# A change to a kernel

A Trainium2 kernel in raw Bass. Each change is traced through the code before it is run; then its result is given, and at the end why.

## The inputs

From the reference program:

~~~python
D_MODEL = 1024
BATCH = 1
SEQ = 128
DEPTH = 1
DEC_BATCH = 1
DEC_SEQ = 256
PAST_LEN = 128
GRID_W = 64
ATTN_HEADS = 8
KV_HEADS = 2
HEAD_DIM = 64
ATTN_WIDTH = ATTN_HEADS * HEAD_DIM
KV_WIDTH = KV_HEADS * HEAD_DIM
ROPE_THETA = 10000.0
Q_BLOCK = 128
GLA_HEADS = 4
GLA_DK = 64
GLA_DV = 128
GLA_K_WIDTH = GLA_HEADS * GLA_DK
GLA_V_WIDTH = GLA_HEADS * GLA_DV
GLA_GATE_RANK = 16
GLA_TAU = 16.0
GLA_CHUNK = 64
N_BRANCHES = 2
IN_WIDTHS = (ATTN_WIDTH, KV_WIDTH, KV_WIDTH, GLA_K_WIDTH, GLA_K_WIDTH, GLA_V_WIDTH, GLA_V_WIDTH,
             2 * GLA_GATE_RANK, N_BRANCHES * D_MODEL)
IN_TOTAL = (ATTN_WIDTH + 2 * KV_WIDTH + 2 * GLA_K_WIDTH + 2 * GLA_V_WIDTH
            + 2 * GLA_GATE_RANK + N_BRANCHES * D_MODEL)
N_GROUPS = 4
EXPERTS_PER_GROUP = 8
N_EXPERTS = N_GROUPS * EXPERTS_PER_GROUP
D_EXPERT = 256
TOP_K_INNER = 2
DEEPNORM_ALPHA = (2.0 * DEPTH) ** 0.25
DEEPNORM_BETA = (8.0 * DEPTH) ** -0.25
LN_EPS = 1e-6
RMS_EPS = 1e-6
~~~

The reference program's inputs, by name, type and shape:

~~~text
x_prompt: float32 [1, 128, 1024]
x_sample: float32 [1, 256, 1024]
cache_k: float32 [1, 1, 128, 2, 64]
cache_v: float32 [1, 1, 128, 2, 64]
state_gla_fwd: float32 [1, 1, 4, 64, 128]
state_gla_bwd: float32 [1, 1, 4, 64, 128]
c: float32 [1, 1024]
c_ctx: float32 [1024]
w_ada: float32 [1, 1024, 6144]
b_ada: float32 [1, 6144]
w_in: float32 [1, 1024, 4384]
q_norm: float32 [1, 64]
k_norm: float32 [1, 64]
gla_w_gate: float32 [1, 2, 16, 256]
gla_b_gate: float32 [1, 2, 256]
gla_norm: float32 [1, 128]
w_br_attn: float32 [1, 512, 1024]
w_br_gla: float32 [1, 512, 1024]
w_out: float32 [1, 1024, 1024]
ln1_g: float32 [1, 1024]
ln1_b: float32 [1, 1024]
router_group_w: float32 [1, 1024, 4]
router_group_b: float32 [1, 4]
router_expert_w: float32 [1, 1024, 32]
router_expert_b: float32 [1, 32]
exp_w_gate: float32 [1, 32, 1024, 256]
exp_w_up: float32 [1, 32, 1024, 256]
exp_w_down: float32 [1, 32, 256, 1024]
ln2_g: float32 [1, 1024]
ln2_b: float32 [1, 1024]
~~~

## The kernel

This version passes the check below. Parts that the changes do not touch are left out, as marked.

~~~python
import numpy as np
from contextlib import ExitStack
import concourse.bass as bass
from concourse import mybir
fp32 = mybir.dt.float32
u32 = mybir.dt.uint32
ALU = mybir.AluOpType
ACT = mybir.ActivationFunctionType
AX = mybir.AxisListType
P = 128
D = 1024
KT = D // P
N_LAT, N_CTX, N_PAST = 256, 128, 128
LAT_TILES, TILES = N_LAT // P, (N_LAT + N_CTX) // P
CTX = TILES - 1
TOKENS = TILES * P
HALF = 512
HEADS, KV, HD = 8, 2, 64
GH, DK, DV = 4, 64, 128
PAIRS = GH // 2
CHUNK = 64
# ... lines 22 to 34 left out
KVL = 2 * KV * HD + 2 * RANK
# ... lines 36 to 48 left out
def constants():
# ... lines 50 to 54 left out
    same = (s // CHUNK) == (t // CHUNK)
# ... lines 56 to 62 left out
    rows = np.arange(P)
# ... lines 64 to 94 left out
FIRST_MG = 5 * TILES
# ... lines 96 to 127 left out
AFTER[8].insert(0, ("rows", 0))
AFTER[14].append(("rows", 1))
for _j, _i in ((14, 2), (17, 0), (20, 1)):
    AFTER[_j] += [("gout2", _i)]
    AFTER[_j + 1] += [("gout3", _i)]
SIG_JOB = FIRST_MG + 12
SIG_BULK = (slice(0, 4), slice(8, 12), slice(4, 8), slice(12, 13))
# ... lines 135 to 140 stand in the diff
        self.at = dict(known or {})
        for n, job in enumerate(jobs):
            b = ring[n % len(ring)]
            self.at[job] = (banks[b], full[b], read[b], uses[b])
            uses[b] += 1
    def bank(self, *job):
        return self.at[job][0]
    def claim(self, pe, *job):
        bank, _, read, k = self.at[job]
        if k:
            pe.wait_ge(read, k)
        return bank
    def filled(self, ins, *job):
        ins.then_inc(self.at[job][1], 1)
    def wait_full(self, eng, *job):
        bank, full, _, k = self.at[job]
        eng.wait_ge(full, k + 1)
        return bank
    def was_read(self, ins, *job):
        ins.then_inc(self.at[job][2], 1)
    def wait_read(self, eng, *job):
        eng.wait_ge(self.at[job][2], self.at[job][3] + 1)
# ... lines 163 to 167 left out
    for kind, ring in zip(HALVED, ((4, 5, 6), (3, 0, 1))):
# ... lines 169 to 172 left out
    for kind, a in STEPS:
# ... lines 174 to 183 left out
        elif kind in ("lr", "z", "kT", "qT", "gT", "pT", "score", "rows"):
# ... lines 185 to 195 left out
def program(nc, T):
    ctx = ExitStack()
    with ctx:
        def sb(name, shape, dt=fp32):
            return ctx.enter_context(nc.sbuf_tensor(name, shape, dt))
        def sem(name):
            return ctx.enter_context(nc.semaphore(name))
# ... lines 203 to 225 left out
        decay = sb("decay", [P, TILES, 8])
# ... lines 227 to 234 left out
        at = [0]
        def carve(*shape):
            n = int(np.prod(shape))
            a = X[:, at[0]:at[0] + n]
            at[0] += n
            assert at[0] <= 24576
            names = [f"x{k}" for k in range(len(shape))]
            if len(shape) > 1:
                a = a.rearrange(f"p ({' '.join(names)}) -> p {' '.join(names)}",
                                **dict(zip(names[1:], shape[1:])))
            return a
        q = carve(TILES, HALF)
        kvl = carve(TILES, KVL)
        gqk = carve(TILES, 2, GH * DK)
        vg = carve(TILES, HALF)
        rg = carve(TILES, HALF)
        logg = carve(TILES, 2, GH * DK)
# ... lines 252 to 262 stand in the diff
        kTl = carve(N_LAT + N_PAST)
        kTc = carve(N_CTX)
        kc = carve(KV * HD)
        vc = carve(KV * HD)
        Pr = carve(4, 3 * P)
# ... lines 268 to 331 left out
        both = sb("both", [P, TILES, NE])
# ... lines 333 to 356 left out
        banks = [ctx.enter_context(nc.psum_tensor(f"bank{i}", [P, HALF], fp32)) for i in range(8)]
# ... lines 358 to 361 left out
        main = Banks((0, 1), banks, full, read, main_jobs(), uses, first.at)
        side = Banks((2, 7, 3), banks, full, read, side_jobs(), uses, first.at)
        outb = [banks[4], banks[5], banks[6]]
        gub = [banks[5], banks[2]]
        acc = [[banks[0], banks[3]], [banks[4], banks[7]], [banks[5], banks[2]]]
# ... lines 367 to 373 stand in the diff
            "settled mod_stored mod_in gate2_in slots_done round_done weights_asked weights_full "
            "w_step cleared zeros_y tok_in sel_ready alpha_ready acc_full gate_in up_in ctx_added").split()}
# ... lines 376 to 388 left out
        O = {n: sem(f"over_{n}") for n in (
# ... lines 390 to 421 left out
        def pick(src, e):
            a = src[:, e:e + 1] if isinstance(e, int) else src[:, bass.ds(e, 1)]
            names = "a b c d"[0:2 * (len(a.shape) - 2) - 1]
# ... lines 425 to 435 left out
        @block.sync
        def _(sp):
# ... lines 438 to 444 stand in the diff
                sp.dma_start(rbias[:, 0:GROUPS], T["router_group_b"].to_broadcast([P, GROUPS])).then_inc(S["params_in"], 16)
                sp.dma_start(rbias[:, GROUPS:GROUPS + NE], T["router_expert_b"].to_broadcast([P, NE]))\
# ... lines 447 to 451 left out
                for d in range(2):
                    sp.dma_start(wgate2[d * RANK:(d + 1) * RANK, d * GH * DK:(d + 1) * GH * DK], T["gla_w_gate"][0, d])\
                        .then_inc(S["small_in"], 16)
                sp.dma_start(kc, T["cache_k"][0, 0].rearrange("t k d -> t (k d)")).then_inc(S["small_in"], 16)
# ... lines 456 to 462 stand in the diff
            for i in range(TILES):
                src = T["x_sample"][0, i * P:(i + 1) * P, :] if i < LAT_TILES else T["x_prompt"][0]
# ... lines 465 to 468 left out
            def load_half(kind, g, landed):
                buf = W[:, WJ[kind, 0] % 2, :]
                ks = slice(4 * g, 4 * g + 4)
# ... lines 472 to 478 left out
            for j, (kind, n) in enumerate(WEIGHTS):
# ... lines 480 to 499 left out
                else:
                    w = buf.rearrange("p (m k n) -> p m k n", m=2, k=4)
                    cols = slice(n * HALF, (n + 1) * HALF)
                    for kv, src in enumerate(T["w_br_attn"][0].rearrange("(a k p) n -> a p k n", a=KV, p=HD)):
                        sp.dma_start(w[kv * HD:(kv + 1) * HD, 0], src[:, :, cols]).then_inc(w_in[j % 2], 16)
                    sp.dma_start(w[:, 1], T["w_br_gla"][0].rearrange("(k p) n -> p k n", p=P)[:, :, cols])\
                        .then_inc(w_in[j % 2], 16)
            sp.wait_ge(S["att_ready"], TILES)
# ... lines 508 to 526 left out
            sp.wait_ge(S["h2_ready"], TILES)
# ... lines 528 to 568 left out
                    sp.dma_start(T["o_prompt"][0][:, 0:HALF], fin(i, 0)[:, 0:HALF]).then_inc(S["out_done"], 16)
            sp.wait_ge(S["out_done"], 16 * (TILES + 1))
        @block.gpsimd
# ... lines 572 to 578 stand in the diff
            asked = [0]
            def power(n):
                asked[0] += 1
                pool.wait_ge(S["pow_asked"], asked[0])
# ... lines 583 to 586 left out
            for kind, a in STEPS:
                if kind == "kprep":
                    power(KV)
                elif kind == "qprep":
                    power(HEADS)
# ... lines 592 to 599 stand in the diff
                            .then_inc(S["at_masked"], 1)
                elif kind == "chainC" and a == 1:
                    side.wait_read(pool, "uC", 1, 0)
                    side.wait_read(pool, "uC", 1, 1)
# ... lines 604 to 610 stand in the diff
                        .then_inc(S["ctx_out"], 16)
                    pool.dma_start(T["o_v"][0, 0].rearrange("t k d -> t (k d)"), kvl[:, CTX, KV * HD:2 * KV * HD])\
                        .then_inc(S["ctx_out"], 16)
            for i in range(TILES):
                power(1)
                power(1)
                pool.wait_ge(S["h2_ready"], i + 1)
# ... lines 618 to 678 left out
            nc.gpsimd.tensor_tensor(fin(CTX, 0), fin(CTX, 0), fin(CTX, 1), ALU.add).then_inc(S["ctx_added"], 1)
# ... lines 680 to 682 left out
        def _(dve):
# ... lines 684 to 686 left out
            def step(ins):
                steps[0] += 1
                ins.then_inc(S["dve_step"], 1)
                dve.wait_ge(S["dve_step"], steps[0])
# ... lines 691 to 695 left out
            def ask_power(out, in_, scale, shift):
                powers[0] += 1
                V.tensor_scalar(out, in_, scale, shift, ALU.mult, ALU.add).then_inc(S["pow_asked"], 1)
# ... lines 699 to 764 left out
            def modulate(g):
                bank = side.wait_full(dve, "modc", g)
                mc = bank[:, 0:4 * KT].rearrange("p (k s) -> p k s", s=2)
                ks = slice(4 * g, 4 * g + 4)
                step(V.tensor_copy(modc[:, ks, :], mc[:, ks, :]))
                ks = slice(KT + 4 * g, KT + 4 * g + 4)
                ins = V.tensor_scalar_add(modc[:, ks, :], mc[:, ks, :], 1.0)
                side.was_read(ins, "modc", g)
                side.wait_read(dve, "modc", g)
                for i in range(TILES):
                    side.wait_read(dve, "xT", i, g)
                    for k in range(4 * g, 4 * g + 4):
                        ins = V.tensor_scalar(hT[:, i, k, :], hT[:, i, k, :], modc[:, KT + k, stream(i):stream(i) + 1],
                                              modc[:, k, stream(i):stream(i) + 1], ALU.mult, ALU.add)
# ... lines 779 to 783 left out
            modulate(0)
            modulation(1)
# ... lines 786 to 794 stand in the diff
                elif kind == "rows":
                    bank = side.wait_full(dve, "rows", a)
                    for r in range(4):
                        rows = slice(32 * r, 32 * r + 2)
                        ins = V.tensor_scalar_add(part[rows, 3, :], bank[rows, :], float((4 * a + 4 + r) // 2 == 4))
                    side.was_read(ins, "rows", a)
                elif kind == "kprep":
                    main.wait_read(dve, "proj", "kvl", 0, a)
# ... lines 803 to 809 left out
                elif kind == "qprep":
                    main.wait_read(dve, "proj", "q", 0, a)
# ... lines 812 to 816 left out
                    tell(V.tensor_copy(q[:, a, :].rearrange("p (j k d) -> p k j d", k=KV, d=HD),
                                       t1.rearrange("p (k j d) -> p k j d", k=KV, d=HD)), "q_ready")
                elif kind == "z":
                    bank = side.wait_full(dve, "z", a)
                    z = logg[:, a].rearrange("p d n -> p (d n)")
                    ins = V.tensor_tensor(z, bank[:, :], zbias[:, :], ALU.add)
                    side.was_read(ins, "z", a)
# ... lines 824 to 829 left out
                elif kind == "cum":
                    ex = [E[:, j] for j in range(3)]
                    side.wait_read(dve, "rest", a)
                    if a:
                        side.wait_full(dve, "kgT", a - 1)
                    qk = gqk[:, a]
                    wide = [qk[:, j, :].unsqueeze(1).to_broadcast([P, 2, GH * DK]) for j in range(2)]
                    V.scalar_tensor_tensor(qkt[:, 0], wide[0], DK ** -0.5, ex[0], ALU.mult, ALU.mult)
                    V.tensor_tensor(qkt[:, 1], wide[1], ex[1], ALU.mult)
# ... lines 839 to 850 stand in the diff
                    if lat and a == 3:
                        continue
                    if lat and a == 0:
                        dve.wait_ge(S["states_in"], 16 * 4)
                    for d in range(2):
# ... lines 856 to 871 stand in the diff
                    bank = side.wait_full(dve, "kT", a)
                    at_ = (2 if a == 3 else a) * P
                    side.was_read(V.tensor_copy(kTc if a == 2 else kTl[:, at_:at_ + P], bank[:, 0:P]), "kT", a)
                elif kind == "gout":
                    dve.wait_ge(S["gla_full"], 1 if a == 2 else 2)
                    tell(V.tensor_copy(og, outb[a][:, :]), "gla_read")
                    step(V.tensor_tensor(tg, og, og, ALU.mult))
                    step(V.tensor_reduce(ss[:, 0:GH], per_head(tg, GH), AX.X, ALU.add))
                    ask_power(ss[:, 0:GH], ss[:, 0:GH], 1.0 / DV, EPS)
                elif kind == "gout2":
                    dve.wait_ge(S["pow_done"], powers[0])
                    step(V.tensor_tensor(per_head(og, GH), per_head(og, GH),
                                         rstd[:, 0:GH].unsqueeze(2).to_broadcast([P, GH, DV]), ALU.mult))
# ... lines 885 to 895 stand in the diff
                    w = 3 * P if i < LAT_TILES else P
                    bank = side.wait_full(dve, "score", a)
                    if a >= 3:
                        side.wait_read(dve, "score", a - 3)
                    V.tensor_reduce(negmax[:, a % 3:a % 3 + 1], bank[:, 0:w], AX.X, ALU.max, negate=True)\
                        .then_inc(S["negmax_ready"], 1)
                    if a % 2 == 1:
                        for n in (a - 1, a):
                            hn = HEAD_JOBS[n][1]
                            side.wait_read(dve, "score", n)
                            step(V.reciprocal(rden[:, i, hn:hn + 1], rowsum[:, i, hn:hn + 1]))
                            V.tensor_scalar(Pr[:, n % 4, 0:w], Pr[:, n % 4, 0:w], rden[:, i, hn:hn + 1], None, ALU.mult)\
                                .then_inc(S["p_ready"], 1)
                elif kind == "pT":
# ... lines 910 to 912 left out
                    if a >= 4:
                        dve.wait_ge(S["pv_done"], a // 2 - 1)
# ... lines 915 to 918 left out
            for c in range(KT):
                dve.wait_ge(S["mg_sig"], SIG_READY[c])
# ... lines 921 to 927 left out
                tell(V.tensor_tensor(mT[:, :, c, :], by_tile[0], by_tile[1], ALU.add), "merged_ready")
            for i in range(TILES):
                for n in range(2):
                    cols = slice(n * HALF, (n + 1) * HALF)
# ... lines 932 to 940 left out
                dve.wait_ge(S["ln1_in"], 32)
# ... lines 942 to 991 left out
            def tables(r):
# ... lines 993 to 998 left out
                rows, back, ready = (gidx, sidx, S["idx_ready"]) if isinstance(r, int) else (gidxo, sidxo, O["idx_ready"])
                V.tensor_copy(rows[:, :], banks[4][:, NE:2 * NE]).then_inc(ready, 1)
                V.tensor_copy(back[:, :], banks[4][:, 0:NE]).then_inc(ready, 1)
                V.tensor_scalar(rkj, rkj, -float(SLOT_ROWS), None, ALU.add).then_inc(S["table_step"], 1)
# ... lines 1003 to 1005 left out
            def row_weights(r):
                lat, ctx = (wl, wc) if isinstance(r, int) else (wlo, wco)
# ... lines 1008 to 1011 left out
                V.tensor_tensor(lat[:, :], banks[4][:, 2 * NE:3 * NE], ctx[:, :], ALU.subtract).then_inc(S["w_step"], 1)
# ... lines 1013 to 1047 left out
            def add_pair(i):
                dve.wait_ge(fin_in[i], 32)
                V.tensor_tensor(fin(i, 0), fin(i, 0), fin(i, 1), ALU.add).then_inc(S["added"], 1)
# ... lines 1051 to 1095 left out
            for i in range(TILES):
# ... lines 1097 to 1103 left out
                for h in range(2):
                    cols = slice(h * HALF, (h + 1) * HALF)
# ... lines 1106 to 1112 left out
                for h in range(2):
                    cols = slice(h * HALF, (h + 1) * HALF)
# ... lines 1115 to 1117 left out
        def _(act):
            A_ = nc.scalar.activation
# ... lines 1120 to 1134 left out
            A_(conde[:, :, :], cond[:, :, :], ACT.Exp, scale=-1.0).then_inc(S["cond_exp"], 1)
            def x_columns(i):
                for g in range(2):
                    bank = side.wait_full(act, "xT", i, g)
                    side.was_read(A_(hT[:, i, 4 * g:4 * g + 4, :].rearrange("p k t -> p (k t)"), bank[:, :], ACT.Copy),
# ... lines 1140 to 1149 left out
            def evict_projection(j):
                kind, n, i = PROJ[j]
                bank = main.wait_full(act, "proj", kind, n, i)
# ... lines 1153 to 1159 stand in the diff
                    act.sem_inc(S["mg_sig"], 1)
            for j, (kind, n, i) in enumerate(PROJ):
                evict_projection(j)
                for what, a in AFTER[j]:
                    if what == "lr":
                        bank = side.wait_full(act, "lr", a)
                        side.was_read(A_(lrT[:, a * P:(a + 1) * P], bank[0:2 * RANK, 0:P], ACT.Copy), "lr", a)
                    elif what == "z":
                        act.wait_ge(S["z_ready"], a + 1)
                        zz = kl[:, a].rearrange("p d n -> p (d n)")
                        A_(zz, zz, ACT.Exp).then_inc(S["lexp"], 1)
                        act.wait_ge(S["lexp"], 2 * a + 1)
                        A_(zz, zz, ACT.Ln, bias=1.0).then_inc(S["lexp"], 1)
                    elif what == "cum":
                        if a:
                            act.wait_ge(S["qk_decayed"], a)
                        bank = side.wait_full(act, "cum", a)
                        flat = [E[:, j2].rearrange("p d n -> p (d n)") for j2 in range(3)]
                        A_(flat[0], bank[:, :], ACT.Exp)
                        side.was_read(A_(flat[1], bank[:, :], ACT.Exp, scale=-1.0), "cum", a)
                        bank = side.wait_full(act, "rest", a)
                        side.was_read(A_(flat[2], bank[:, :], ACT.Exp), "rest", a)
                        bank = side.wait_full(act, "decay", a)
# ... lines 1183 to 1207 stand in the diff
                    elif what == "score":
                        ti, h = HEAD_JOBS[a]
                        w = 3 * P if ti < LAT_TILES else P
                        act.wait_ge(S["negmax_ready"], a + 1)
# ... lines 1212 to 1214 left out
                        ins = A_(Pr[:, a % 4, 0:w], bank[:, 0:w], ACT.Exp, bias=negmax[:, a % 3:a % 3 + 1],
                                 accum_out=rowsum[:, ti, h:h + 1])
                        side.was_read(ins, "score", a)
                    elif what == "aout":
                        act.wait_ge(S["pv_done"], PAIRED * ATT_ORDER[a])
                        A_(attnT[:, a].rearrange("p k t -> p (k t)"), outb[a][:, :], ACT.Copy).then_inc(S["att_ready"], 1)
                if j == SIG_JOB:
                    for m in (j - 1, j):
                        main.wait_read(act, "proj", *PROJ[m])
                    for done in SIG_BULK:
                        m = mgs[:, done, :]
                        A_(m, m, ACT.Sigmoid).then_inc(S["mg_sig"], 1)
                for what, a in AFTER[j]:
                    if what == "rows":
                        side.wait_read(act, "rows", a)
# ... lines 1230 to 1241 left out
            act.wait_ge(S["pv_done"], len(HEAD_JOBS) // 2)
            act.wait_ge(S["gated"], TILES)
# ... lines 1244 to 1257 left out
            act.wait_ge(S["merged_ready"], KT)
            for j in range(2):
                act.dma_start(ln1(j), (T["ln1_g"], T["ln1_b"])[j].to_broadcast([P, D])).then_inc(S["ln1_in"], 16)
# ... lines 1261 to 1265 left out
            act.wait_ge(S["h2_ready"], TILES)
# ... lines 1267 to 1269 left out
            A_(gtmp[:, :, :], gtmp[:, :, :], ACT.Exp).then_inc(S["exp_done"], 1)
            act.wait_ge(S["exp_asked"], 2)
            A_(rv[:, 3, :], rv[:, 3, :], ACT.Exp).then_inc(S["exp_done"], 1)
            def tokens(b, done):
                A_(xTe[:, b].rearrange("p k n -> p (k n)"), banks[0][:, :], ACT.Copy).then_inc(done, 1)
            def experts(r):
                with act.Fori(0, NE) as it:
# ... lines 1277 to 1279 left out
                    A_(xTo, banks[0][:, :], ACT.Copy).then_inc(O["xTe_ready"], 1)
                    act.wait_ge(O["gu_full"], n + 1)
                    settle(act)
                    A_(sgo, banks[5][:, 0:P], ACT.Silu).then_inc(O["silu_ready"], 1)
            act.wait_ge(S["xTe_full"], 1)
            tokens(0, S["xTe_ready"])
            for n in range(NE):
# ... lines 1287 to 1289 left out
                A_(sg, gub[n % 2][:, 0:P], ACT.Silu).then_inc(S["silu_ready"], 1)
# ... lines 1291 to 1298 left out
        def _(pe):
            mm, tp = nc.tensor.matmul, nc.tensor.transpose
# ... lines 1301 to 1306 left out
            def modulation(n):
# ... lines 1308 to 1315 left out
                for g in range(2):
# ... lines 1317 to 1322 left out
                    for j in range(4):
                        ins = mm(bank[32 * j:32 * j + 32, :], csil[:, 4 * g + j, :], wg[:, j, :], start=g == 0, stop=g == 1,
                                 skip_group_check=True)
# ... lines 1326 to 1335 left out
            def keep_busy(count):
                for _ in range(count):
                    mm(banks[6][:, :], ident, cst[:, 0:HALF], start=True, stop=True)
# ... lines 1339 to 1346 left out
            def project_half(kind, i, g):
# ... lines 1348 to 1354 left out
                cols = KVL if kind == "kvl" else HALF
# ... lines 1356 to 1358 left out
                if g:
                    main.filled(ins, "proj", kind, 0, i)
                    if i == TILES - 1:
                        main.wait_full(pe, "proj", kind, 0, i)
# ... lines 1363 to 1386 left out
            def project(kind, n, i):
# ... lines 1388 to 1393 left out
                if i == TILES - 1:
                    main.wait_full(pe, "proj", kind, n, i)
                    used(pe.nop(), kind, n)
            def project_gate(n, c):
# ... lines 1398 to 1402 left out
                if c == MGC - 1:
                    main.wait_full(pe, "proj", "mg", n, c)
                    used(pe.nop(), "mg", n)
            def intra(a):
                pe.wait_ge(S["at_masked"], 2 * a + 2)
                if a == 0:
                    main.wait_read(pe, "proj", "vg", 0, TILES - 1)
                for d in range(2):
                    for h in range(GH):
                        ins = mm(outb[a][:, h * DV:(h + 1) * DV], A[:, d, h, :], vg[:, a, h * DV:(h + 1) * DV],
                                 start=d == 0 and h == 0, stop=False, skip_group_check=True)
                ins.then_inc(S["intra_done"], 1)
            def chain(lat, a):
                St, name = (Sl, "uL") if lat else (Sc, "uC")
                where = []
                for d in range(2):
                    c = a if d == 0 else (3 if lat else 1) - a
                    where.append((c // 2, c % 2) if lat else (CTX, c))
                if lat and a == 0:
                    pe.wait_ge(S["states_in"], 64)
                if a:
                    for d in range(2):
# ... lines 1425 to 1433 stand in the diff
                if lat and a == 3:
                    return
                for d, (tile, c) in enumerate(where):
                    bank = side.claim(pe, name, a, d)
                    for pr in range(PAIRS):
# ... lines 1439 to 1445 stand in the diff
            def four(job, src):
                bank = side.claim(pe, *job)
                for j in range(4):
                    ins = tp(bank[:, j * P:(j + 1) * P], src(j), ident)
                side.filled(ins, *job)
            gla_order = {2: 1, 0: 2, 1: 3}
            for j, (kind, n, i) in enumerate(PROJ):
# ... lines 1453 to 1458 left out
                for what, a in AFTER[j]:
                    if what == "ada":
                        modulation(a)
                    elif what == "rows":
                        bank = side.claim(pe, "rows", a)
                        for r in range(4):
                            main.wait_read(pe, "ada", 4 * a + 4 + r)
                            ins = mm(bank[32 * r:32 * r + 2, :], const("selcol"), part[:, r, :], start=True, stop=True,
                                     skip_group_check=True)
                        side.filled(ins, "rows", a)
                    elif what == "lr":
                        if a == 0:
                            pe.wait_ge(S["small_in"], 16 * 5)
                        main.wait_read(pe, "proj", "kvl", 0, a)
                        bank = side.claim(pe, "lr", a)
                        side.filled(tp(bank[0:2 * RANK, 0:P], kvl[:, a, 2 * KV * HD:KVL], ident), "lr", a)
                    elif what == "z":
                        side.wait_read(pe, "lr", a)
                        bank = side.claim(pe, "z", a)
# ... lines 1478 to 1483 stand in the diff
                            for d, x_ in enumerate("fb"):
                                ins = mm(bank[:, d * GH * DK:(d + 1) * GH * DK], const(f"{m}_{x_}"), logg[:, a, d, :],
                                         start=True, stop=True)
                            side.filled(ins, job, a)
                        bank = side.claim(pe, "decay", a)
                        for d in range(2):
                            for pr in range(PAIRS):
                                c = 4 * d + 2 * pr
                                ins = mm(bank[:, c:c + 2], logg[:, a, d, pr * P:(pr + 1) * P], const("chunks"),
                                         start=True, stop=True)
                        side.filled(ins, "decay", a)
                    elif what == "tr":
                        pe.wait_ge(S["qk_decayed"], a + 1)
                        for job, m in (("qgT", 0), ("kgT", 1)):
                            four((job, a), lambda jj: qkt[:, m, jj // 2, (jj % 2) * P:(jj % 2 + 1) * P])
# ... lines 1499 to 1511 stand in the diff
                        chain(what == "chainL", a)
                    elif what == "kT":
                        if a < TILES:
                            pe.wait_ge(S["kprepped"], a + 1)
                        bank = side.claim(pe, "kT", a)
                        side.filled(tp(bank[:, 0:P], kvl[:, a, 0:KV * HD] if a < TILES else kc, ident), "kT", a)
                    elif what == "qT":
                        pe.wait_ge(S["q_ready"], a + 1)
                        four(("qT", a), lambda jj: q[:, a, jj * P:(jj + 1) * P])
                    elif what == "gT":
                        pe.wait_ge(S["gated"], gla_order[a])
                        four(("gT", a), lambda jj: rg[:, a, jj * P:(jj + 1) * P])
                    elif what == "score":
# ... lines 1525 to 1529 left out
                        bank = side.claim(pe, "score", a)
# ... lines 1531 to 1534 left out
                    elif what == "pT":
                        ti, h = HEAD_JOBS[a]
                        pe.wait_ge(S["p_ready"], a + 1)
# ... lines 1538 to 1541 left out
                    elif what == "pv":
# ... lines 1543 to 1548 left out
                        for c, v in enumerate(vals):
                            for kv in range(KV):
                                rows = slice(kv * HD, (kv + 1) * HD)
# ... lines 1552 to 1554 left out
                        ins.then_inc(S["pv_done"], 1)
            for c in range(KT):
                w = weights("br", c // 4).rearrange("p (m k n) -> p m k n", m=2, k=4)
                if c == 0:
                    pe.wait_ge(S["att_ready"], TILES)
# ... lines 1560 to 1570 left out
            for i in range(TILES):
                for n in range(2):
# ... lines 1573 to 1575 left out
                    for k in range(KT):
                        pe.wait_ge(S["merged_ready"], k + 1)
                        ins = mm(bank[:, :], mT[:, i, k, :], w[:, k, :], start=k == 0, stop=k == KT - 1)
                    main.filled(ins, "wo", n, i)
            def second_transposes(i):
                pe.wait_ge(S["h2_ready"], i + 1)
# ... lines 1582 to 1600 left out
            for i in range(1, TILES):
                ins = mm(bank[:, i * NE:TILES * NE], const("ones"), flat[:, 0:(TILES - i) * NE], start=False, stop=True,
                         skip_group_check=True)
# ... lines 1604 to 1621 left out
            def weight_table():
                for j in range(TOPK * TILES):
                    ins = mm(banks[4][:, 2 * NE:3 * NE], Rk[j], idrw[:, j], start=j == 0, stop=j == TOPK * TILES - 1,
                             skip_group_check=True)
# ... lines 1626 to 1631 left out
            def last_gate_up(bank, x_, w, done):
                wg, wu = ebuf[w][0]
                for landed, a, b, wx in ((S["gate_in"], 0, P, wg), (S["up_in"], P, 2 * P, wu)):
                    pe.wait_ge(landed, 16)
                    for k in range(KT):
                        h, c = k // 4, k % 4
                        for hh in range(2):
                            ins = mm(bank[hh * 64:hh * 64 + 64, a:b], x_[:, c, h * 64:h * 64 + 64],
                                     wx[:, k, hh::2], start=k == 0 and a == 0, stop=k == KT - 1,
                                     skip_group_check=True)
                ins.then_inc(done, 1)
            def gate_up(bank, x_, w, done):
                wg, wu = ebuf[w][0]
                for k in range(KT):
# ... lines 1646 to 1651 left out
                    for a, b, rhs in parts:
                        for hh in range(2):
                            ins = mm(bank[hh * 64:hh * 64 + 64, a:b], x_[:, c, h * 64:h * 64 + 64],
                                     rhs(hh), start=k == 0 and a == 0, stop=k == KT - 1,
                                     skip_group_check=True)
                ins.then_inc(done, 1)
            def down(wd, done, hT_=None):
                hT_ = hidT if hT_ is None else hT_
                for hh in range(2):
                    for o in range(2):
                        ins = mm(banks[6][o * 64:o * 64 + 64, :], hT_[:, hh * 64:hh * 64 + 64],
                                 wd[hh][:, o * HALF:(o + 1) * HALF], start=hh == 0, stop=hh == 1,
                                 skip_group_check=True)
# ... lines 1665 to 1689 left out
            def residual(i, h):
                mm(acc[i][h][:, :], alphaI, x1(i)[:, h * HALF:(h + 1) * HALF], start=True, stop=False,
                   skip_group_check=True)
# ... lines 1693 to 1760 left out
            for i in range(TILES):
# ... lines 1762 to 1770 left out
                for h in range(2):
                    mm(acc[i][h][:, :], ident, fin(i, 0)[:, h * HALF:(h + 1) * HALF], start=False, stop=False,
                       skip_group_check=True)
# ... lines 1774 to 1791 left out
    for n, shape in _OUTS:
# ... lines 1793 to 1796 left out
~~~

## The check

Each version is built for the chip and then run in the instruction-level simulator with its race detector on. The run must end, and the outputs must be finite and agree with the reference within bounds. A version can fail by a data race, a semaphore race, a deadlock, NaN or inf, wrong values, a read of memory that it has not written, or a refusal by the build. The simulator fills memory that was never written with NaN and refuses most reads of bytes that still belong to an earlier tile.

## Change 1, to the kernel above

~~~diff
--- before.py
+++ after.py
@@ -135,6 +135,7 @@
 SIG_READY = [2] * 4 + [4, 5, 6, 7]
 STEPS = [x for j in range(len(PROJ)) for x in AFTER[j]]
 FILL_START = 6
+FILL_CUM = (1, 0, 0)
 FILL_NORM, FILL_ROUTER, FILL_RANK, FILL_GATHER = 4, 5, 2, 4
 class Banks:
     def __init__(self, ring, banks, full, read, jobs, uses, known=None):
@@ -252,11 +253,11 @@
         E = carve(3, 2, GH * DK)
         qkt = carve(2, 2, GH * DK)
         kl = carve(TILES, 2, GH * DK)
-        qgT = carve(TILES, 4, P)
-        kgz = carve(4, 2, P)
+        Sl = carve(2, PAIRS, DV)
+        Sc = carve(2, PAIRS, DV)
+        qgz = carve(TILES, 2, 4, P)
+        kg = carve(2, 4, P)
         A = carve(2, GH, P)
-        Sl = carve(2, PAIRS, 2 * DV)
-        Sc = carve(2, PAIRS, 2 * DV)
         og = carve(HALF)
         tg = carve(HALF)
         qT = carve(TILES, 4, P)
@@ -367,7 +368,7 @@
         S = {n: sem(n) for n in (
             "consts_in cond_in params_in states_in zeros_set cond_exp cond_silu x_normed pow_asked "
             "pow_done dve_step small_in kprepped qk_decayed at_masked intra_done gla_full gla_read "
-            "negmax_ready q_ready pv_done gout_exp att_ready p_ready gated merged_ready mg_sig ln1_in h2_ready "
+            "negmax_ready q_ready pv_done att_ready p_ready gated merged_ready mg_sig ln1_in h2_ready "
             "h2_stored exp_asked exp_done ln2_in both_ready rank_ready zeros_g lexp logg_ready "
             "onehot_ready tables_full idx_ready xTe_full xTe_ready gu_full silu_ready hid_ready hT_full "
             "hT_ready y_full y_ready moe_done ctx_out out_ready out_done table_step z_ready added "
@@ -438,7 +439,7 @@
             sp.dma_start(cst[:, :], T["consts"][:, 0:NCONST]).then_inc(S["consts_in"], 16)
             def small_loads():
                 sp.wait_ge(S["zeros_set"], 5)
-                sp.wait_ge(S["zeros_g"], 5)
+                sp.wait_ge(S["zeros_g"], 3)
                 for dst, src in ((qnorm, T["q_norm"]), (knorm, T["k_norm"]), (gnorm, T["gla_norm"]),
                                  (zbias, T["gla_b_gate"].rearrange("a j n -> a (j n)"))):
                     sp.dma_start(dst[:, :], src.to_broadcast([P, dst.shape[1]])).then_inc(S["params_in"], 16)
@@ -456,7 +457,7 @@
                 sp.dma_start(vc, T["cache_v"][0, 0].rearrange("t k d -> t (k d)")).then_inc(S["small_in"], 16)
                 for d, src in enumerate((T["state_gla_fwd"], T["state_gla_bwd"])):
                     for hh in range(2):
-                        sp.dma_start(Sl[hh * DK:(hh + 1) * DK, d, :, hh * DV:(hh + 1) * DV],
+                        sp.dma_start(Sl[hh * DK:(hh + 1) * DK, d],
                                       src[0, 0].rearrange("(a b) d e -> b d a e", b=2)[hh]).then_inc(S["states_in"], 16)
             wi = T["w_in"][0].rearrange("(k p) n -> p k n", p=P)
             wa = T["w_ada"][0].rearrange("(p k) n -> p k n", k=KT)
@@ -572,7 +573,7 @@
         def _(pool):
             for a in (csil[:, :, :], abias[:, :, :], og, tg, wgate2[0:2 * RANK, :]):
                 nc.gpsimd.memset(a, 0.0).then_inc(S["zeros_set"], 1)
-            for a in (Sl, Sc, kgz, A):
+            for a in (qgz, A):
                 nc.gpsimd.memset(a, 0.0).then_inc(S["zeros_g"], 1)
             nc.gpsimd.memset(zu[:, :], 0).then_inc(S["zeros_g"], 1)
             pool.wait_ge(S["consts_in"], 16)
@@ -592,8 +593,9 @@
                 elif kind == "gout":
                     power(GH)
                 elif kind == "at":
+                    for hh in range(2):
+                        side.wait_read(pool, "at", a, hh)
                     for d in range(2):
-                        side.wait_read(pool, "at", a, d)
                         sgn = 1 if d == 0 else -1
                         nc.gpsimd.affine_select(out=A[:, d], in_=A[:, d], compare_op=ALU.is_ge, fill=0.0, base=0,
                                                 pattern=[[0, GH], [sgn, P]], channel_multiplier=-sgn)\
@@ -604,7 +606,7 @@
                     for d, o in ((0, T["o_sf"]), (1, T["o_sb"])):
                         for hh in range(2):
                             pool.dma_start(o[0, 0].rearrange("(a b) d e -> b d a e", b=2)[hh],
-                                           Sc[hh * DK:(hh + 1) * DK, d, :, hh * DV:(hh + 1) * DV])\
+                                           Sc[hh * DK:(hh + 1) * DK, d])\
                                 .then_inc(S["ctx_out"], 16)
                     pool.wait_ge(S["kprepped"], TILES)
                     pool.dma_start(T["o_k"][0, 0].rearrange("t k d -> t (k d)"), kvl[:, CTX, 0:KV * HD])\
@@ -786,9 +788,6 @@
             modulation(3)
             modulate(1)
             dve.wait_ge(S["params_in"], 16 * 7)
-            def block_rows(hh):
-                return slice(hh * DK, (hh + 1) * DK)
-            gla_order = {2: 0, 0: 1, 1: 2}
             for kind, a in STEPS:
                 if kind == "ada":
                     modulation(a)
@@ -839,12 +838,9 @@
                     tell(V.tensor_tensor(kl[:, a], wide[1], ex[2], ALU.mult), "qk_decayed")
                 elif kind == "tr":
                     bank = side.wait_full(dve, "kgT", a)
-                    if a:
-                        side.wait_full(dve, "at", a - 1, 1)
-                    b4 = bank[:, :].rearrange("p (j t) -> p j t", j=4)
-                    for hh in range(2):
-                        ins = V.tensor_copy(kgz[block_rows(hh), :, hh, :], b4[block_rows(hh)])
-                    side.was_read(ins, "kgT", a)
+                    if a >= 2:
+                        side.wait_full(dve, "at", a - 2, 1)
+                    side.was_read(V.tensor_copy(kg[:, a % 2].rearrange("p j t -> p (j t)"), bank[:, :]), "kgT", a)
                 elif kind in ("chainL", "chainC"):
                     lat = kind == "chainL"
                     St = Sl if lat else Sc
@@ -856,16 +852,13 @@
                         c = a if d == 0 else (3 if lat else 1) - a
                         tile, cc = (c // 2, c % 2) if lat else (CTX, c)
                         bank = side.wait_full(dve, "uL" if lat else "uC", a, d)
-                        for pr in range(PAIRS):
-                            for hh in range(2):
-                                rows, cols = block_rows(hh), slice(hh * DV, (hh + 1) * DV)
-                                u = bank[rows, pr * 2 * DV + hh * DV:pr * 2 * DV + (hh + 1) * DV]
-                                st = St[rows, d, pr, cols]
-                                if not lat and a == 0:
-                                    ins = V.tensor_copy(st, u)
-                                else:
-                                    dc = decay[rows, tile, d * 4 + pr * 2 + cc:d * 4 + pr * 2 + cc + 1]
-                                    ins = V.scalar_tensor_tensor(st, st, dc, u, ALU.mult, ALU.add)
+                        if not lat and a == 0:
+                            ins = V.tensor_copy(St[:, d].rearrange("p r e -> p (r e)"), bank[:, 0:PAIRS * DV])
+                        else:
+                            for pr in range(PAIRS):
+                                dc = decay[:, tile, d * 4 + pr * 2 + cc:d * 4 + pr * 2 + cc + 1]
+                                ins = V.scalar_tensor_tensor(St[:, d, pr, :], St[:, d, pr, :], dc,
+                                                             bank[:, pr * DV:(pr + 1) * DV], ALU.mult, ALU.add)
                         side.was_read(ins, "uL" if lat else "uC", a, d)
                         side.wait_read(dve, "uL" if lat else "uC", a, d)
                 elif kind == "kT":
@@ -885,11 +878,7 @@
                     step(V.tensor_tensor(per_head(og, GH), per_head(og, GH),
                                          gnorm[:, :].unsqueeze(1).to_broadcast([P, GH, DV]), ALU.mult))
                 elif kind == "gout3":
-                    dve.wait_ge(S["gout_exp"], gla_order[a] + 1)
-                    ex = E[:, a].rearrange("p d n -> p (d n)")
-                    step(V.tensor_scalar_add(ex, ex, 1.0))
-                    step(V.reciprocal(ex, ex))
-                    step(V.tensor_tensor(og, og, ex, ALU.mult))
+                    main.wait_read(dve, "proj", "rg", 0, a)
                     tell(V.tensor_tensor(rg[:, a, :], rg[:, a, :], og, ALU.mult), "gated")
                 elif kind == "score":
                     i, h = HEAD_JOBS[a]
@@ -1153,7 +1142,8 @@
                 dst = {"kvl": lambda: kvl[:, i, :], "gqk": lambda: gqk[:, i].rearrange("p a b -> p (a b)"),
                        "vg": lambda: vg[:, i, :], "q": lambda: q[:, i, :], "rg": lambda: rg[:, i, :],
                        "mg": lambda: mgs[:, MGC * n + i, :]}[kind]()
-                ins = A_(dst, bank[:, 0:dst.shape[1]], ACT.Sigmoid if j > SIG_JOB else ACT.Copy)
+                how = ACT.Silu if kind == "rg" else ACT.Sigmoid if j > SIG_JOB else ACT.Copy
+                ins = A_(dst, bank[:, 0:dst.shape[1]], how)
                 main.was_read(ins, "proj", kind, n, i)
                 if j > SIG_JOB:
                     main.wait_read(act, "proj", kind, n, i)
@@ -1183,25 +1173,23 @@
                         side.was_read(A_(decay[:, a, :], bank[:, 0:8], ACT.Exp), "decay", a)
                     elif what == "tr":
                         bank = side.wait_full(act, "qgT", a)
-                        side.was_read(A_(qgT[:, a].rearrange("p j t -> p (j t)"), bank[:, :], ACT.Copy), "qgT", a)
+                        for hh in range(2):
+                            rows = slice(hh * DK, (hh + 1) * DK)
+                            ins = A_(qgz[rows, a, hh].rearrange("p j t -> p (j t)"), bank[rows, :], ACT.Copy)
+                        side.was_read(ins, "qgT", a)
                     elif what == "at":
                         if a:
                             act.wait_ge(S["intra_done"], a)
-                        for d in range(2):
-                            bank = side.wait_full(act, "at", a, d)
-                            b4 = bank[:, :].rearrange("p (h t) -> p h t", h=GH)
+                        for hh in range(2):
+                            bank = side.wait_full(act, "at", a, hh)
+                            b4 = bank[:, :].rearrange("p (d r t) -> p d r t", d=2, r=PAIRS)
                             for c in range(2):
                                 rows = slice(c * CHUNK, (c + 1) * CHUNK)
-                                ins = A_(A[rows, d, :, rows], b4[rows, :, rows], ACT.Copy)
-                            side.was_read(ins, "at", a, d)
+                                ins = A_(A[rows, :, hh::2, rows], b4[rows, :, :, rows], ACT.Copy)
+                            side.was_read(ins, "at", a, hh)
                     elif what == "qT":
                         bank = side.wait_full(act, "qT", a)
                         side.was_read(A_(qT[:, a].rearrange("p j t -> p (j t)"), bank[:, :], ACT.Copy), "qT", a)
-                    elif what == "gout":
-                        main.wait_read(act, "proj", "rg", 0, a)
-                        act.wait_ge(S["qk_decayed"], TILES)
-                        A_(E[:, a].rearrange("p d n -> p (d n)"), rg[:, a, :], ACT.Exp, scale=-1.0)\
-                            .then_inc(S["gout_exp"], 1)
                     elif what == "gT":
                         bank = side.wait_full(act, "gT", a)
                         side.was_read(A_(glaT[:, a].rearrange("p k t -> p (k t)"), bank[:, :], ACT.Copy), "gT", a)
@@ -1425,9 +1413,10 @@
                         side.wait_read(pe, name, a - 1, d)
                 if lat or a:
                     for d, (tile, c) in enumerate(where):
-                        for pr in range(PAIRS):
-                            rows = slice(c * CHUNK, (c + 1) * CHUNK)
-                            ins = mm(outb[tile][rows, pr * 2 * DV:(pr + 1) * 2 * DV], qgT[:, tile, 2 * d + pr, rows],
+                        rows = slice(c * CHUNK, (c + 1) * CHUNK)
+                        for h in range(GH):
+                            pr, hh = h // 2, h % 2
+                            ins = mm(outb[tile][rows, h * DV:(h + 1) * DV], qgz[:, tile, hh, 2 * d + pr, rows],
                                      St[:, d, pr, :], start=False, stop=False, skip_group_check=True)
                     if (lat and a == 3) or not lat:
                         ins.then_inc(S["gla_full"], 1)
@@ -1439,7 +1428,7 @@
                         rows = slice(c * CHUNK, (c + 1) * CHUNK)
                         for hh in range(2):
                             h = 2 * pr + hh
-                            ins = mm(bank[hh * DK:(hh + 1) * DK, h * DV:(h + 1) * DV],
+                            ins = mm(bank[hh * DK:(hh + 1) * DK, pr * DV:(pr + 1) * DV],
                                      kl[rows, tile, d, h * DK:(h + 1) * DK], vg[rows, tile, h * DV:(h + 1) * DV],
                                      start=True, stop=True, skip_group_check=True)
                     side.filled(ins, name, a, d)
@@ -1478,6 +1467,7 @@
                         side.filled(mm(bank[:, :], lrT[:, a * P:(a + 1) * P], wgate2[0:2 * RANK, :], start=True, stop=True),
                                     "z", a)
                     elif what == "cum":
+                        keep_busy(FILL_CUM[a])
                         pe.wait_ge(S["logg_ready"], a + 1)
                         for job, m in (("cum", "incl"), ("rest", "excl")):
                             bank = side.claim(pe, job, a)
@@ -1499,13 +1489,14 @@
                     elif what == "at":
                         side.wait_read(pe, "qgT", a)
                         side.wait_read(pe, "kgT", a)
-                        for d in range(2):
-                            bank = side.claim(pe, "at", a, d)
-                            for h in range(GH):
-                                jj = 2 * d + h // 2
-                                ins = mm(bank[:, h * P:(h + 1) * P], kgz[:, jj, h % 2, :], qgT[:, a, jj, :],
+                        two = [side.claim(pe, "at", a, hh) for hh in range(2)]
+                        for jj in range(2 * PAIRS):
+                            for hh in range(2):
+                                rows = slice(hh * DK, (hh + 1) * DK)
+                                ins = mm(two[hh][:, jj * P:(jj + 1) * P], kg[rows, a % 2, jj, :], qgz[rows, a, hh, jj, :],
                                          start=True, stop=True)
-                            side.filled(ins, "at", a, d)
+                                if jj == 2 * PAIRS - 1:
+                                    side.filled(ins, "at", a, hh)
                     elif what == "intra":
                         intra(a)
                     elif what in ("chainL", "chainC"):
~~~

### Trace

1. Hunks in diff order.
- `FILL_CUM = (1, 0, 0)` is added.
- Carves in X: `qgT`, `kgz` and the wide `Sl`, `Sc` go; compact `Sl`, `Sc`, plus `qgz` and a two-slot `kg`, come.
- Semaphore `gout_exp` goes.
- SP waits `zeros_g` 3, not 5.
- State load writes `Sl[hh rows, d]`.
- Pool memsets `qgz`, `A`, then `zu`.
- Pool "at" waits for both reads first.
- Pool stores `Sc[hh rows, d]`.
- DVE loses `block_rows` and `gla_order`.
- DVE "tr" copies into `kg[:, a % 2]`.
- DVE chain updates use full partitions.
- `gout3` drops the sigmoid arithmetic.
- ACT evicts `rg` with Silu.
- ACT "tr" fills two halves of `qgz`; "at" is indexed by `hh`; the "gout" branch goes.
- PE changes: inter matmul per head, `u` in `pr*DV` columns, a filler on bank 6, "at" by row halves.

2. Space in X, in fp32 elements. Old block: 1536+1024+1024+1024+1024 = 5632. New: 512+512+3072+1024+1024 = 6144, so +512 (2 KiB). With RANK 16, KVL is 288 and the printed carves sum as follows: q 1536, kvl 864, gqk, vg, rg, logg, E 1536 each (10080), qkt 1024, kl 1536 (12640), new block (18784), og and tg 1024, qT 1536 (21344), kTl 384, kTc, kc, vc 384, Pr 1536 = 23648. The limit `at[0] <= 24576` leaves 928 elements, 3712 bytes. Lines 268 to 331 are left out, so further carves there cannot be excluded; nothing printed exceeds the limit. Later overlays of X by offset are unseen too.

3. Does the lower zero count still cover everything? Pool increments: `qgz` 1, `A` 2, `zu` 3. `sp.wait_ge(S["zeros_g"], 3)` is met only after all three. Other waits on this name, if any, are not printed.

4. Is `qgz` zeroed before ACT writes halves of it? SP waits 3 before the parameter and small loads. DVE waits `params_in` 16*7 before STEPS; PE needs `small_in` 80 at lr 0, and `qk_decayed` before the qgT transposes. ACT waits for qgT full. The memset is therefore ordered before ACT's writes and before PE's reads of the zero half. For tile a, hh=0 writes partitions 0-63 of `qgz[..., a, 0]` and hh=1 writes 64-127 of `[..., a, 1]`; the other halves stay zero.

5. Without memsets, are `Sl` and `Sc` whole before reading? Four DMAs (d 0,1; hh 0,1) write [64, 2, 128] each: all of `Sl`. PE and DVE wait `states_in` 64. For `Sc`, a=0 skips the inter product, and `tensor_copy(St[:, d]..., bank[:, 0:PAIRS * DV])` writes all 256 columns on 128 partitions. The bank holds those: pr 0,1 times hh 0,1 write `[hh*64, pr*128]`. Each matmul has `start=True`. The pr=1 start clears bits over its quadrants, not data, as the Trainium skill (PSUM) says, and none accumulates. No NaN.

6. Does the inter product give the right head? h=3: pr=1, hh=1, stationary `qgz[:, tile, 1, 2d+1, rows]`, nonzero only on partitions 64-127, moving `St[:, d, 1, :]`, whose partitions 64-127 hold head 3. Output columns 384-512. Correct, and the other half multiplies finite values by zero.

7. Decay: the decay matmul uses `logg[:, a, d, pr*P:(pr+1)*P]`, so partition p belongs to head 2pr + p//64, matching `St[:, d, pr, :]`. One full-partition operation replaces two half ones. Its tensor inputs are one SBUF and one PSUM, with a [P,1] SBUF scalar: legal. PE's reads of St come before u is filled, and DVE waits u full before updating; `side.wait_read(dve, ...)` and PE's `side.wait_read(pe, name, a - 1, d)` order the next use. The final `Sc` stores follow `wait_read` of uC 1, 0 and 1, 1; source [64, 2, 128] matches `d a e`.

8. "at" on PE. `two` claims two banks before filling either. Could this block? Printed claims wait only on an earlier job's read; in a ring of (2, 7, 3) consecutive jobs get different banks, and the prior users are then jobs n-3 and n-2. With the job list hidden, adjacency is not visible, but the keys `("at", a, 0/1)` are unchanged. The prior reads do not wait on this "at": `kg` waits on at a-2.

9. Row halves 0-63 and 64-127 are different row tiles. May they run together? The skill forbids different row tiles in one PSUM bank at once; hh=0 goes only to `two[0]`, hh=1 only to `two[1]`. Both operands start on the same partition, 0 or 64. Trips: jj=0 columns 0-127, jj=3 columns 384-511, with `filled` on each bank's last. Matmuls complete in program order by the TensorE page, so hh=0's increment covers its four.

10. ACT reads bank hh as (d, r, t) and writes `A[rows, :, hh::2, rows]`: shapes [64, 2, 2, 64] on both sides; jj=2d+r goes to head 2r+hh. hh=1, d=1, r=0: jj=2, head 1. Correct. Each d now needs both banks, and Pool waits for both reads before the first `affine_select`. ACT waits `intra_done` a before overwriting A.

11. `kg` slots: a=0 slot 0, a=1 slot 1, a=2 slot 0 after `wait_full(dve, "at", 0, 1)`, PE's last matmul on that tile. PE waits kgT read before reading. Chain reads do not touch `kg`. Closed.

12. Gate: old value rg·sigmoid(rg)·og; new is silu(rg)·og. DVE `main.wait_read(dve, "proj", "rg", 0, a)` orders ACT's eviction before the multiply; `og` was completed by a `step` in gout2. The rg jobs sit below FIRST_MG = 15 and gout3 starts at AFTER[15], so no circular wait. Removing ACT's Exp and `gout_exp` leaves no printed waiter.

13. Filler: `keep_busy(1)` at cum 0 writes bank 6. Who else uses it? The first halved kind's third tile, read by ACT, then `outb[2]`, and much later the experts' `down`. For the ACT read, PE has already passed the "z" wait on lr 0's read, and projections after the halved ones claim banks 0 and 1, whose reads ACT does after the earlier evictions. ACT is strict FIFO. The exact AFTER position of cum 0 is left out. The needed chain kvl, lr, z, cum makes a late position likely.

14. Weighing. No printed line fails. The riskiest new access is PE's concurrent row-half write in "at", closed by `two = [side.claim(pe, "at", a, hh) for hh in range(2)]`, which gives separate banks. The remaining risks lie in unseen lines: the carve total, filler placement and overlays of X. The forecast is a pass.

Verdict before the run: it passes the check (chance of passing: 78 in 100).

### Result

The version passed the check. It also gave the right result on a Trainium2 chip.

## Why change 1 passed

A near version failed with a data race:

~~~text
PsumBankConflict: PSUM bank conflict (core 0): PE WRITE(bank4) and the earlier PE WRITE(bank4) both use PSUM bank 4, partitions 0-31, and nothing orders them: the earlier instruction is PE instruction #345 and engine PE is only synchronized with PE instructions through #327. PSUM collision: two Tensor Engine matmuls from different row tiles (stationary operands at SBUF partitions 0 and 64, tiling mode 64x64) write the same PSUM bank quadrant (partitions 0-63 and 0-63) without ordering. The PE array runs different row tiles of one tiling mode concurrently; on trn2 this is NRT error 1004 (PSUM_COLLISION) at 4 or more fp32 columns per matmul and silently wrong sums at 1-2 columns.
[cut]
~~~

From that version to this one (the hunks that bear on the fault; 3 others are left out):

~~~diff
--- before.py
+++ after.py
@@ -574,5 +574,6 @@
             for a in (csil[:, :, :], abias[:, :, :], og, tg, wgate2[0:2 * RANK, :]):
                 nc.gpsimd.memset(a, 0.0).then_inc(S["zeros_set"], 1)
-            nc.gpsimd.memset(A, 0.0).then_inc(S["zeros_g"], 1)
+            for a in (qgz, A):
+                nc.gpsimd.memset(a, 0.0).then_inc(S["zeros_g"], 1)
             nc.gpsimd.memset(zu[:, :], 0).then_inc(S["zeros_g"], 1)
             pool.wait_ge(S["consts_in"], 16)
@@ -1173,5 +1174,8 @@
                     elif what == "tr":
                         bank = side.wait_full(act, "qgT", a)
-                        side.was_read(A_(qgT[:, a].rearrange("p j t -> p (j t)"), bank[:, :], ACT.Copy), "qgT", a)
+                        for hh in range(2):
+                            rows = slice(hh * DK, (hh + 1) * DK)
+                            ins = A_(qgz[rows, a, hh].rearrange("p j t -> p (j t)"), bank[rows, :], ACT.Copy)
+                        side.was_read(ins, "qgT", a)
                     elif what == "at":
                         if a:
@@ -1411,10 +1415,8 @@
                     for d, (tile, c) in enumerate(where):
                         rows = slice(c * CHUNK, (c + 1) * CHUNK)
-                        for hh in range(2):
-                            heads = slice(hh * DK, (hh + 1) * DK)
-                            for pr in range(PAIRS):
-                                h = 2 * pr + hh
-                                ins = mm(outb[tile][rows, h * DV:(h + 1) * DV], qgT[heads, tile, 2 * d + pr, rows],
-                                         St[heads, d, pr, :], start=False, stop=False, skip_group_check=True)
+                        for h in range(GH):
+                            pr, hh = h // 2, h % 2
+                            ins = mm(outb[tile][rows, h * DV:(h + 1) * DV], qgz[:, tile, hh, 2 * d + pr, rows],
+                                     St[:, d, pr, :], start=False, stop=False, skip_group_check=True)
                     if (lat and a == 3) or not lat:
                         ins.then_inc(S["gla_full"], 1)
~~~

The easiest place to break is the inter-chunk product in `chain`, where several heads write one bank of `outb[tile]`. This version uses `qgz[:, tile, hh, 2 * d + pr, rows]` against `St[:, d, pr, :]`: every stationary operand spans all 128 partitions, so all heads use one row tile. The zeros from `for a in (qgz, A):` survive in the half that ACT's `qgz[rows, a, hh]` copy leaves alone, so the other head's state in `St` contributes nothing.

The near version sliced instead: `qgT[heads, tile, 2 * d + pr, rows]` with `St[heads, d, pr, :]`. With `hh` 0 and 1 the stationary operand starts at partition 0 and 64, while the output stays on the same 64 partitions of one bank. The message names this: row tiles at 0 and 64, tiling mode 64x64, bank 4, partitions 0-63. Bank 4 is `outb[0]`; the exact source pair is likely these matmuls with chunk row `c` = 0.

The rule comes from the message and from the Trainium skill's PSUM page: different row tiles of one tiling mode may not write one bank × quadrant unordered. The 64-row products kept in "at" obey it through two banks, `two = [side.claim(pe, "at", a, hh) for hh in range(2)]`.

The trace in hindsight. The forecast was right. Step 9 applied the deciding rule, row tiles against banks, but only to "at". Step 6 checked the chain product for values alone and did not say that its full-partition operands also avoid a row-tile collision, which is the danger the near version shows. The sums in step 2 recount to 23648, leaving 928 elements. Steps 2, 8 and 13 rested on left-out lines: whether any carves follow, the side job order, and where cum 0 falls, which was called likely. The pass settles these for the build and the simulator, and the right result on the chip agrees with it.

To carry over. When a change splits a matmul's contraction into partition halves, check for each half which bank and quadrant it writes: halves of one tiling mode starting at partitions 0 and 64 need different banks, different quadrants or ordering, or a full-height operand with zeros in the other half.
